# Tail output stores split: seven tiles, one tile as sixteen 8-partition DMAs, four tiles, then a four-tile final store

A Trainium2 kernel in Tile, reviewed for correctness before it was run.

## The reference

~~~python
import numpy as np
def setup_inputs():
    batch, m, k, n = 16, 512, 1024, 768
    return {
        "x": np.random.randn(batch, m, k).astype(np.float32),
        "weight": np.random.randn(k, n).astype(np.float32),
        "scale": np.float32(0.1),
        "add_value": np.random.randn(batch, m, n).astype(np.float32),
    }
def reference(x: np.ndarray, weight: np.ndarray, scale: float,
              add_value: np.ndarray) -> np.ndarray:
    return (scale * np.matmul(x, weight) + add_value).astype(np.float32)
import numpy as _np_drawn
_drawn = setup_inputs
def setup_inputs():
    _np_drawn.random.seed(67363958)
    return _drawn()
~~~

## The kernel before

This version passed the check below.

~~~python
import dataclasses
from contextlib import ExitStack
import concourse.bass as bass
import concourse.tile as tile
from concourse import mybir
from concourse._compat import with_exitstack
P = 128
G = 8
R = 16
X_SLOTS = 16
A_SLOTS = 32
CUT = 512
MM_BUFS = 4
XT_TILES = 4
VA_BUFS = 2
MOVE = 4
AHEAD = 4
HALF_BLOCK, PAST = 64, 4
STREAM = [
    ("w", 0, 4), ("w", 4, 4), ("a", 0, 8),
    ("x", 8, 8), ("a", 8, 8), ("x", 16, 8), ("a", 16, 8), ("x", 24, 8),
    ("a", 24, 8), ("x", 32, 8), ("o", 0, 8), ("o", 8, 8), ("a", 32, 8), ("x", 40, 8),
    ("a", 40, 8), ("x", 48, 8), ("o", 16, 8), ("o", 24, 8), ("a", 48, 4), ("x", 56, 4),
    ("a", 52, 4), ("x", 60, 4), ("a", 56, 8), ("o", 32, 16), ("o", 48, 8),
]
FIRST, LAST = (0, 8), (56, 8)
@with_exitstack
def tile_matmul_scale_add_kernel(
    ctx: ExitStack,
    tc: tile.TileContext,
    x: bass.AP,
    weight: bass.AP,
    scale: float,
    add_value: bass.AP,
    out: bass.AP,
):
    nc = tc.nc
    bf16 = mybir.dt.bfloat16
    fp32 = mybir.dt.float32
    x_f = x.flatten_outer_dims()
    add_f = add_value.flatten_outer_dims()
    out_f = out.flatten_outer_dims()
    M, K = x_f.shape
    _, N = weight.shape
    T = M // P
    KC = K // (2 * P)
    KJ = 2 * KC
    x_v = x_f.rearrange("(g p t) k -> p g t k", p=P, t=R)
    add_v = add_f.rearrange("(g p t) n -> p g t n", p=P, t=R)
    out_v = out_f.rearrange("(g p t) n -> p g t n", p=P, t=R)
    w_v = weight.rearrange("(c p r) n -> p c (r n)", p=P, r=2)
    def rows(view, s, n):
        assert s // R == (s + n - 1) // R
        return view[:, s // R, s % R:s % R + n, :]
    psum = ctx.enter_context(
        tc.tile_pool(name="psum", bufs=1, space=bass.MemoryType.PSUM))
    xs = nc.alloc_sbuf_tensor("xs", [P, X_SLOTS, K], fp32).ap()
    const = ctx.enter_context(tc.tile_pool(name="const", bufs=1))
    ao = const.tile([P, A_SLOTS, N], fp32, name="ao")
    w_bf = const.tile([P, KJ, N], bf16, name="w_bf")
    va = [const.tile([P, MOVE * KC, 4, 64], bf16, name=f"va{i}") for i in range(VA_BUFS)]
    xt = const.tile([P, XT_TILES, KC, P], fp32, name="xt")
    mm = psum.tile([P, MM_BUFS, 1024], fp32, name="mm")
    w_sem = [tc.alloc_semaphore(f"w{i}") for i in range(2)]
    x_sem = [tc.alloc_semaphore(f"x{i}") for i in range(X_SLOTS // MOVE)]
    a_sem, a_late = (tc.alloc_semaphore(n) for n in ("a", "a_late"))
    o_sem = [tc.alloc_semaphore(f"o{i}") for i in range(2)]
    by_act, by_pool, pool_go, turned, casts, done, made = (
        tc.alloc_semaphore(name)
        for name in ("by_act", "by_pool", "pool_go", "turned", "casts", "done", "made"))
    TURNED = MOVE * VA_BUFS
    MADE = TURNED + 2 + MM_BUFS - 2
    def slot(t):
        return (t + G) % A_SLOTS
    def sync_engine(eng):
        loads, stores, known = [], [], {}
        def need(sem, value):
            if known.get(sem, 0) < value:
                eng.wait_ge(sem, value)
                known[sem] = value
        for op, s, n in STREAM:
            last = s + n - 1
            if op == "w":
                dst = ao[:, s:s + n, :].rearrange("p (c r) n -> p c (r n)", r=2)
                move, sem = eng.dma_start(dst, w_v[:, s // 2:(s + n) // 2, :]), w_sem[s // 4]
            elif op == "x":
                k = s % X_SLOTS
                if last >= X_SLOTS:
                    moved = 8 * (last + 1 - X_SLOTS) // MOVE
                    need(by_act, moved)
                    need(by_pool, moved)
                move = eng.dma_start(xs[:, k:k + n, :], rows(x_v, s, n))
                sem = x_sem[k // MOVE]
            elif op == "a":
                if loads and s % G == 0:
                    need(a_sem, 16 * len(loads))
                if slot(s) == 0:
                    need(casts, KJ)
                if s >= A_SLOTS:
                    i = next(j for j, (a, b) in enumerate(stores) if a <= s - A_SLOTS < a + b)
                    need(o_sem[i % 2], 16 * (i // 2 + 1))
                move = eng.dma_start(ao[:, slot(s):slot(s) + n, :], rows(add_v, s, n))
                if s % G:
                    sem = a_late
                else:
                    sem = a_sem
                    loads.append((s, n))
            else:
                i = len(stores)
                if i > 1:
                    need(o_sem[i % 2], 16 * (i // 2))
                need(made, MADE + last + 1)
                move = eng.dma_start(rows(out_v, s, n), ao[:, slot(s):slot(s) + n, :])
                sem = o_sem[i % 2]
                stores.append((s, n))
            move.then_inc(sem, 16)
            if op == "x" and n == 2 * MOVE:
                eng.sem_inc(x_sem[k // MOVE + 1], 16)
    def mover(eng, copy, parity, count, go=None):
        if go is None:
            eng.preload_act_table(mybir.ActivationFunctionType.Copy)
        with eng.Fori(16, 16 * (T // X_SLOTS) + 1, 16) as i:
            for q in range(X_SLOTS // MOVE):
                eng.wait_ge(x_sem[q], i)
                eng.wait_ge(turned, i + (4 * q - 12) if q < 3 else i)
                if go is not None:
                    eng.sem_inc(go, 1)
                k = MOVE * q
                src = xs[:, k:k + MOVE, :].rearrange("p i (c b k) -> p (i c) b k", b=4, k=64)
                for a in (parity, parity + 2):
                    for b in range(4):
                        copy(va[q % VA_BUFS][32 * b:32 * b + 32, :, a, :],
                             src[32 * a:32 * a + 32, :, b, :]).then_inc(count, 1)
    def vector_engine(eng):
        ao_g = ao.rearrange("p (g t) n -> p g t n", t=G)
        def cast_w(s, n):
            eng.wait_ge(w_sem[s // 4], 16)
            eng.tensor_copy(w_bf[:, s:s + n, :], ao[:, s:s + n, :]).then_inc(casts, n)
        def turn(move, half, moves=None):
            if half == 0:
                eng.wait_ge(by_act, moves)
                eng.wait_ge(by_pool, moves)
            q = 2 * half * KC
            eng.transpose(
                xt[:, 2 * half:2 * half + 2, :, :].rearrange("p i c m -> p (i c m)"),
                va[move % VA_BUFS][:, q:q + 2 * KC, :, :].bitcast(fp32).rearrange("p c a k -> p (c a k)"),
            ).then_inc(turned, 2)
        def finish(pair, at, products):
            eng.wait_ge(done, products)
            a = ao_g[:, at, 2 * pair:2 * pair + 2, :]
            q = 2 * (pair % 2)
            eng.scalar_tensor_tensor(
                a, mm[:, q:q + 2, 0:N], float(scale), a,
                op0=mybir.AluOpType.mult, op1=mybir.AluOpType.add).then_inc(made, 2)
        def group(i, at, last):
            eng.wait_ge(a_sem, i)
            for p in range(4):
                if p == 2 and not last:
                    eng.wait_ge(a_late, i)
                finish(p, at, i + (4 * p - 12) if p < 3 else i)
                if p < 2 or not last:
                    turn(1 if p < 2 else 0, p % 2, i + 8 if p == 2 else i)
        cast_w(0, 4)
        cast_w(4, 4)
        turn(0, 0, 8)
        turn(0, 1)
        with eng.Fori(16, 2 * T, 16) as i:
            group(i, bass.ds((i // 16) % (A_SLOTS // G), 1), False)
        eng.addr_align(HALF_BLOCK, offset=PAST)
        s = slot(T - G) // G
        group(2 * T, slice(s, s + 1), True)
    def product(eng, acc, x_j, w_j, j):
        eng.ldweights(x_j, tile_position=(0, 0))
        for n0, n1 in ((0, CUT), (CUT, N)):
            m = eng.add_instruction(mybir.InstMatmult(
                start_tensor_calc=(j == 0), stop_tensor_calc=(j == KJ - 1),
                tile_size=(P, P), tile_position=(0, 0), ldweights=False,
                name=nc.get_next_instruction_name(), engine=eng.engine,
                ins=[eng.lower_ap(w_j[:, n0:n1]), eng.lower_ap(x_j, for_matmul_weights=True)],
                outs=[eng.lower_ap(acc[:, n0:n1])]))
        return m
    def tensor_engine(eng):
        eng.sem_inc(x_sem[1], 16)
        eng.sem_inc(turned, TURNED)
        eng.sem_inc(made, MADE)
        eng.sem_inc(a_late, 16 * (T // G - 2))
        eng.wait_ge(casts, KJ)
        with eng.Fori(TURNED + 2, TURNED + 2 + T, XT_TILES) as i:
            for q in range(XT_TILES):
                if q % 2 == 0:
                    eng.wait_ge(turned, i + q if q else i)
                    eng.wait_ge(made, i + q if q else i)
                for j in range(KJ):
                    x2 = xt[:, q, j // 2, :].bitcast(bf16).rearrange("p (m r) -> p r m", r=2)
                    m = product(eng, mm[:, q, :], x2[:, j % 2, :], w_bf[:, j, :], j)
                if q % 2:
                    m.then_inc(done, 4)
    s, n = FIRST
    place = dataclasses.replace(xs[:, s:s + n, :], dep_tracking_offset=P * X_SLOTS * K)
    first = nc.sync.dma_start(place, rows(x_v, s, n))
    first.then_inc(x_sem[0], 16)
    tc.no_tile_sem_insts.add(first.ins.name)
    with tc.tile_critical(no_gpsimd_drain=True):
        sync_engine(nc.sync)
        mover(nc.scalar, nc.scalar.copy, 0, by_act)
        nc.scalar.addr_align(HALF_BLOCK, offset=PAST)
        mover(nc.gpsimd, nc.gpsimd.tensor_copy, 1, by_pool, pool_go)
        nc.gpsimd.addr_align(HALF_BLOCK, offset=PAST)
        vector_engine(nc.vector)
        tensor_engine(nc.tensor)
    s, n = LAST
    nc.sync.dma_start(rows(out_v, s, n), ao[:, slot(s):slot(s) + n, :])
_INS = ['x', 'weight', 'scale', 'add_value']
_OUTS = [((16, 512, 768), 'float32')]
_NUMBERS = {'scale': 0.10000000149011612}
def kernel(**inputs):
    import numpy as _np
    import concourse.bacc as _bacc
    import concourse.tile as _tile
    from concourse import mybir as _mybir
    from concourse.bass_utils import run_bass_kernel_spmd as _run
    nc = _bacc.Bacc("TRN2", target_bir_lowering=False, num_devices=1)
    arrays, args = {}, []
    for name in _INS:
        if name in _NUMBERS:
            args.append(_NUMBERS[name])
            continue
        a = _np.ascontiguousarray(inputs[name])
        if a.dtype.kind in "iu":
            a = a.astype(_np.int64)
        arrays[f"in_{name}_dram"] = a
        args.append(nc.dram_tensor(f"in_{name}_dram", a.shape, _mybir.dt.from_np(a.dtype), kind="ExternalInput").ap())
    for i, (shape, dtype) in enumerate(_OUTS):
        dt = _mybir.dt.from_np(_np.dtype(dtype))
        args.append(nc.dram_tensor(f"out_{i}_dram", shape, dt, kind="ExternalOutput").ap())
    with _tile.TileContext(nc) as tc:
        tile_matmul_scale_add_kernel(tc, *args)
    r = _run(nc, [arrays], core_ids=[0])
    got = tuple(r.results[0][f"out_{i}_dram"] for i in range(len(_OUTS)))
    return got[0]
~~~

## The change

The change shortens the end of the kernel by storing the last sixteen row tiles in finer pieces. Tiles 48 to 54 go out in one DMA, and tile 55 goes out as sixteen small DMAs of eight partitions four apart. Tiles 56 to 59 leave as soon as half of the last group is finished, so the store after the critical section carries only tiles 60 to 63. The new stores get semaphores of their own, so they need not wait for earlier stores on `o_sem`.

~~~diff
--- before.py
+++ after.py
@@ -20,11 +20,13 @@
     ("w", 0, 4), ("w", 4, 4), ("a", 0, 8),
     ("x", 8, 8), ("a", 8, 8), ("x", 16, 8), ("a", 16, 8), ("x", 24, 8),
     ("a", 24, 8), ("x", 32, 8), ("o", 0, 8), ("o", 8, 8), ("a", 32, 8), ("x", 40, 8),
     ("a", 40, 8), ("x", 48, 8), ("o", 16, 8), ("o", 24, 8), ("a", 48, 4), ("x", 56, 4),
-    ("a", 52, 4), ("x", 60, 4), ("a", 56, 8), ("o", 32, 16), ("o", 48, 8),
+    ("a", 52, 4), ("x", 60, 4), ("a", 56, 8), ("o", 32, 16), ("o", 48, 7),
+    ("few", 55, 1), ("o", 56, 4),
 ]
-FIRST, LAST = (0, 8), (56, 8)
+FIRST, LAST = (0, 8), (60, 4)
+FEW, STEP = 8, 4
 @with_exitstack
 def tile_matmul_scale_add_kernel(
     ctx: ExitStack,
     tc: tile.TileContext,
@@ -64,8 +66,9 @@
     w_sem = [tc.alloc_semaphore(f"w{i}") for i in range(2)]
     x_sem = [tc.alloc_semaphore(f"x{i}") for i in range(X_SLOTS // MOVE)]
     a_sem, a_late = (tc.alloc_semaphore(n) for n in ("a", "a_late"))
     o_sem = [tc.alloc_semaphore(f"o{i}") for i in range(2)]
+    few_sem, end_sem = (tc.alloc_semaphore(name) for name in ("few", "end"))
     by_act, by_pool, pool_go, turned, casts, done, made = (
         tc.alloc_semaphore(name)
         for name in ("by_act", "by_pool", "pool_go", "turned", "casts", "done", "made"))
     TURNED = MOVE * VA_BUFS
@@ -104,8 +107,20 @@
                     sem = a_late
                 else:
                     sem = a_sem
                     loads.append((s, n))
+            elif op == "few":
+                need(made, MADE + last + 1)
+                for p in range(0, P, FEW * STEP):
+                    for q in range(p, p + STEP):
+                        part = slice(q, q + (FEW - 1) * STEP + 1, STEP)
+                        eng.dma_start(rows(out_v, s, n)[part], ao[part, slot(s):slot(s) + n, :]
+                                      ).then_inc(few_sem, 16)
+                continue
+            elif last == T - LAST[1] - 1:
+                need(made, MADE + last + 1)
+                move = eng.dma_start(rows(out_v, s, n), ao[:, slot(s):slot(s) + n, :])
+                sem = end_sem
             else:
                 i = len(stores)
                 if i > 1:
                     need(o_sem[i % 2], 16 * (i // 2))
~~~

## The check

The check is the build for the chip, then a run in the instruction-level simulator with its race detector on. The run must end, and the outputs must be finite and agree with the reference within bounds. The ways it can end:

A. it passes
B. a data race: two accesses to the same memory (SBUF, PSUM or DRAM) that nothing orders
C. a semaphore race: a wait that different increments can meet, or an increment or clear that is not ordered with a wait and can change what the wait sees
D. deadlock or hang: instructions wait on each other for ever, whether the build finds the cycle, the simulator stops, or the run times out
E. NaN or inf turns up in an output or on the way
F. wrong values: finite, but they differ from the reference by more than the check allows
G. a read of memory that was never written or still holds another tile's data, or an access out of bounds
H. the build refuses the kernel: no space, an operand or instruction that the hardware rules do not allow, or a check of the builder such as low-precision accumulation
I. the chip stops the program with an error

## The review, before the run

The change touches only the sync engine's stream, two new semaphores and the last store. With these shapes `T` is 64, `KJ` is 8, `MADE` is 12 and `slot(t)` is `(t + 8) % 32`.

**Coverage of the output.** The stores now cover 0–47 as before, then 48–54, 55, 56–59 and 60–63. All pass the assert in `rows`, since 48–63 share `s // R` = 3. For tile 55, `p` takes 0, 32, 64, 96 and `q` takes `p` to `p + 3`. `slice(q, q + 29, 4)` gives eight partitions, and the four values of `q` fill each block of 32. The largest slice is `slice(99, 128, 4)`, ending at 127. No row is missed or written twice.

**Order between the vector engine and the stores.**
- `made` starts at 12 through `eng.sem_inc(made, MADE)` and rises by 2 per `finish`.
- Store (48,7) waits for 12 + 55 = 67. The count passes from 66 to 68 when tiles 54 and 55 finish, so only that increment can meet the wait.
- The "few" branch waits for 68, the same event.
- Store (56,4) waits for 72, reached after the second `finish` of the last group, which is tiles 58 and 59.
- A threshold that falls between two counts is not new. The movers already wait for 4 on `turned`, which starts with an increment of 8.

**Slots of `ao`.** Store (48,7) reads slots 24–30, "few" reads 31, (56,4) reads 0–3 and the last store reads 4–7. While (56,4) is in flight the vector engine writes only slots 4–7. No later load or `finish` rewrites 24–31 or 0–3, because `("a", 56, 8)` was issued earlier. The vector engine waits for that load through `a_sem` at 128, which is 8 loads times 16.

**Branch selection.** `elif last == T - LAST[1] - 1` tests for 59, which among the "o" entries only (56,4) has. That branch sets `move` and `sem` for the common `move.then_inc(sem, 16)`. The "few" branch adds its own increments and uses `continue`. Neither appends to `stores`, and no later entry looks there.

**Semaphores.** `few_sem` takes 16 × 16 = 256 and `end_sem` takes 16. Nothing waits on either, so sixteen DMAs sharing `few_sem` cannot meet a wait early. The earlier version also left its last two increments on `o_sem` unwaited and passed. (48,7) is store 5 and needs `o_sem[1]` at 32, already known from `("a", 56, 8)`.

**Deadlock.** Every load is issued before the changed entries. The values 67, 68 and 72 are all below the final 76, and no engine waits for the new stores.

**Final store.** It follows the critical section as before and reads a subset of the earlier range. Its ordering after the vector engine's last write is unchanged.

**Stepped partitions.** `ao[part, ...]` steps four partitions in dim 0, and this deserves the least trust. The Trainium skill's page "SBUF — State Buffer" limits dim 0 to a step of one row for compute engines only. Its page "DMA: Bandwidth & Descriptors" says that a DMA takes its partition from dim 0 and warns about later dims that step partitions. Here only dim 0 does so. Both sides have shape [8, 1, 768] with contiguous 3072-byte runs, eight per DMA, and float32 on both ends with no cast. The issuing queue is the sync engine's, which may carry a plain copy. What remains is a builder or tracker that might not accept a partition step.

**Unordered output writes.** The sixteen DMAs write interleaved but disjoint DRAM rows. The earlier stores (0,8) and (8,8) also interleave within each partition's 16 rows and were unordered, so a detector that compared only outer bounds would have objected before.

**Numerics.** No arithmetic changed, and neither the PSUM banks nor the bf16 path is touched.

Chances: A 88%, B 3%, C 2%, D 1%, E 0.5%, F 1.5%, G 1%, H 2.5%, I 0.5%.

Forecast: A.

## The result

The version failed with a semaphore race.

~~~text
SemaphoreRace: Pool (I-515) clears semaphore 110:few from 256 to 0 but is not ordered after these increments of it, which may then land after it:
  SP (I-134) (incremented it to 16)
  SP (I-135) (incremented it to 32)
  SP (I-136) (incremented it to 48)
  SP (I-137) (incremented it to 64)
  SP (I-138) (incremented it to 80)
  SP (I-139) (incremented it to 96)
  SP (I-140) (incremented it to 112)
  SP (I-141) (incremented it to 128)
~~~

## The repair

A later version passed the same check. Against the failing version:

~~~diff
--- before.py
+++ after.py
@@ -15,17 +15,18 @@
 VA_BUFS = 2
 MOVE = 4
 AHEAD = 4
-HALF_BLOCK, PAST = 64, 4
+HALF_BLOCK, PAST, SYNC_AT = 64, 4, 4
 STREAM = [
     ("w", 0, 4), ("w", 4, 4), ("a", 0, 8),
-    ("x", 8, 8), ("a", 8, 8), ("x", 16, 8), ("a", 16, 8), ("x", 24, 8),
-    ("a", 24, 8), ("x", 32, 8), ("o", 0, 8), ("o", 8, 8), ("a", 32, 8), ("x", 40, 8),
-    ("a", 40, 8), ("x", 48, 8), ("o", 16, 8), ("o", 24, 8), ("a", 48, 4), ("x", 56, 4),
-    ("a", 52, 4), ("x", 60, 4), ("a", 56, 8), ("o", 32, 16), ("o", 48, 7),
-    ("few", 55, 1), ("o", 56, 4),
+    ("x", 8, 8), ("a", 8, 8), ("x", 16, 8), ("a", 16, 16), ("x", 24, 8),
+    ("x", 32, 8), ("a+", 16, 16), ("o", 0, 8), ("o", 9, 6), ("a", 32, 8), ("x", 40, 8),
+    ("a", 40, 8), ("x", 48, 8), ("o", 16, 8), ("o", 24, 8), ("a", 48, 8), ("x", 56, 4),
+    ("x", 60, 4), ("a", 56, 8), ("o", 32, 16), ("o", 48, 12),
+    ("o", 60, 4),
 ]
-FIRST, LAST = (0, 8), (60, 4)
-FEW, STEP = 8, 4
+FIRST, ENDING = (0, 8), 48
+PAIR, TURN_AT = slice(8, 16, 7), 2
+BY_POOL = [(122, 6), (0, 98), (98, 24)]
 @with_exitstack
 def tile_matmul_scale_add_kernel(
     ctx: ExitStack,
@@ -63,28 +64,35 @@
     va = [const.tile([P, MOVE * KC, 4, 64], bf16, name=f"va{i}") for i in range(VA_BUFS)]
     xt = const.tile([P, XT_TILES, KC, P], fp32, name="xt")
     mm = psum.tile([P, MM_BUFS, 1024], fp32, name="mm")
+    end_sem = nc.alloc_semaphore("ending")
     w_sem = [tc.alloc_semaphore(f"w{i}") for i in range(2)]
     x_sem = [tc.alloc_semaphore(f"x{i}") for i in range(X_SLOTS // MOVE)]
-    a_sem, a_late = (tc.alloc_semaphore(n) for n in ("a", "a_late"))
+    a_sem = tc.alloc_semaphore("a")
     o_sem = [tc.alloc_semaphore(f"o{i}") for i in range(2)]
-    few_sem, end_sem = (tc.alloc_semaphore(name) for name in ("few", "end"))
+    aside_sem = tc.alloc_semaphore("aside")
     by_act, by_pool, pool_go, turned, casts, done, made = (
         tc.alloc_semaphore(name)
         for name in ("by_act", "by_pool", "pool_go", "turned", "casts", "done", "made"))
     TURNED = MOVE * VA_BUFS
     MADE = TURNED + 2 + MM_BUFS - 2
+    W_AT = A_SLOTS - KJ
     def slot(t):
-        return (t + G) % A_SLOTS
+        return t % A_SLOTS
+    def store_pair(eng, p, n):
+        assert PAIR.stop <= R and PAIR.stop <= A_SLOTS
+        eng.dma_start(out_v[p:p + n, 0, PAIR, :], ao[p:p + n, PAIR, :]).then_inc(aside_sem, 16)
     def sync_engine(eng):
-        loads, stores, known = [], [], {}
+        groups, stores, known = 0, [], {}
         def need(sem, value):
             if known.get(sem, 0) < value:
                 eng.wait_ge(sem, value)
                 known[sem] = value
-        for op, s, n in STREAM:
+        for at, (op, s, n) in enumerate(STREAM):
+            if at == SYNC_AT:
+                eng.addr_align(HALF_BLOCK, offset=PAST, max_nops=0)
             last = s + n - 1
             if op == "w":
-                dst = ao[:, s:s + n, :].rearrange("p (c r) n -> p c (r n)", r=2)
+                dst = ao[:, W_AT + s:W_AT + s + n, :].rearrange("p (c r) n -> p c (r n)", r=2)
                 move, sem = eng.dma_start(dst, w_v[:, s // 2:(s + n) // 2, :]), w_sem[s // 4]
             elif op == "x":
                 k = s % X_SLOTS
@@ -95,46 +103,38 @@
                 move = eng.dma_start(xs[:, k:k + n, :], rows(x_v, s, n))
                 sem = x_sem[k // MOVE]
             elif op == "a":
-                if loads and s % G == 0:
-                    need(a_sem, 16 * len(loads))
-                if slot(s) == 0:
+                if groups:
+                    need(a_sem, 16 * groups)
+                if last == A_SLOTS - 1:
                     need(casts, KJ)
+                if s <= PAIR.start + A_SLOTS <= last:
+                    need(aside_sem, 16 * len(BY_POOL))
                 if s >= A_SLOTS:
-                    i = next(j for j, (a, b) in enumerate(stores) if a <= s - A_SLOTS < a + b)
+                    i = next(j for j, (a, b) in enumerate(stores) if a <= last - 1 - A_SLOTS < a + b)
                     need(o_sem[i % 2], 16 * (i // 2 + 1))
                 move = eng.dma_start(ao[:, slot(s):slot(s) + n, :], rows(add_v, s, n))
-                if s % G:
-                    sem = a_late
-                else:
-                    sem = a_sem
-                    loads.append((s, n))
-            elif op == "few":
-                need(made, MADE + last + 1)
-                for p in range(0, P, FEW * STEP):
-                    for q in range(p, p + STEP):
-                        part = slice(q, q + (FEW - 1) * STEP + 1, STEP)
-                        eng.dma_start(rows(out_v, s, n)[part], ao[part, slot(s):slot(s) + n, :]
-                                      ).then_inc(few_sem, 16)
+                sem = a_sem
+                groups += 1
+            elif op == "a+":
+                need(a_sem, 16 * groups)
+                eng.sem_inc(a_sem, 16 * (n // G - 1))
+                groups += n // G - 1
                 continue
-            elif last == T - LAST[1] - 1:
-                need(made, MADE + last + 1)
-                move = eng.dma_start(rows(out_v, s, n), ao[:, slot(s):slot(s) + n, :])
-                sem = end_sem
             else:
                 i = len(stores)
                 if i > 1:
                     need(o_sem[i % 2], 16 * (i // 2))
                 need(made, MADE + last + 1)
                 move = eng.dma_start(rows(out_v, s, n), ao[:, slot(s):slot(s) + n, :])
-                sem = o_sem[i % 2]
+                sem = o_sem[i % 2] if s < ENDING else end_sem
                 stores.append((s, n))
             move.then_inc(sem, 16)
             if op == "x" and n == 2 * MOVE:
                 eng.sem_inc(x_sem[k // MOVE + 1], 16)
-    def mover(eng, copy, parity, count, go=None):
+    def mover(eng, copy, parity, count, go=None, first=0, turns=T // X_SLOTS):
         if go is None:
             eng.preload_act_table(mybir.ActivationFunctionType.Copy)
-        with eng.Fori(16, 16 * (T // X_SLOTS) + 1, 16) as i:
+        with eng.Fori(16 * (first + 1), 16 * (first + turns) + 1, 16) as i:
             for q in range(X_SLOTS // MOVE):
                 eng.wait_ge(x_sem[q], i)
                 eng.wait_ge(turned, i + (4 * q - 12) if q < 3 else i)
@@ -150,7 +150,7 @@
         ao_g = ao.rearrange("p (g t) n -> p g t n", t=G)
         def cast_w(s, n):
             eng.wait_ge(w_sem[s // 4], 16)
-            eng.tensor_copy(w_bf[:, s:s + n, :], ao[:, s:s + n, :]).then_inc(casts, n)
+            eng.tensor_copy(w_bf[:, s:s + n, :], ao[:, W_AT + s:W_AT + s + n, :]).then_inc(casts, n)
         def turn(move, half, moves=None):
             if half == 0:
                 eng.wait_ge(by_act, moves)
@@ -170,8 +170,6 @@
         def group(i, at, last):
             eng.wait_ge(a_sem, i)
             for p in range(4):
-                if p == 2 and not last:
-                    eng.wait_ge(a_late, i)
                 finish(p, at, i + (4 * p - 12) if p < 3 else i)
                 if p < 2 or not last:
                     turn(1 if p < 2 else 0, p % 2, i + 8 if p == 2 else i)
@@ -180,8 +178,7 @@
         turn(0, 0, 8)
         turn(0, 1)
         with eng.Fori(16, 2 * T, 16) as i:
-            group(i, bass.ds((i // 16) % (A_SLOTS // G), 1), False)
-        eng.addr_align(HALF_BLOCK, offset=PAST)
+            group(i, bass.ds((i // 16 + A_SLOTS // G - 1) % (A_SLOTS // G), 1), False)
         s = slot(T - G) // G
         group(2 * T, slice(s, s + 1), True)
     def product(eng, acc, x_j, w_j, j):
@@ -198,7 +195,6 @@
         eng.sem_inc(x_sem[1], 16)
         eng.sem_inc(turned, TURNED)
         eng.sem_inc(made, MADE)
-        eng.sem_inc(a_late, 16 * (T // G - 2))
         eng.wait_ge(casts, KJ)
         with eng.Fori(TURNED + 2, TURNED + 2 + T, XT_TILES) as i:
             for q in range(XT_TILES):
@@ -210,6 +206,8 @@
                     m = product(eng, mm[:, q, :], x2[:, j % 2, :], w_bf[:, j, :], j)
                 if q % 2:
                     m.then_inc(done, 4)
+    for eng in (nc.scalar, nc.vector):
+        eng.addr_align(HALF_BLOCK, offset=PAST, max_nops=0)
     s, n = FIRST
     place = dataclasses.replace(xs[:, s:s + n, :], dep_tracking_offset=P * X_SLOTS * K)
     first = nc.sync.dma_start(place, rows(x_v, s, n))
@@ -218,13 +216,19 @@
     with tc.tile_critical(no_gpsimd_drain=True):
         sync_engine(nc.sync)
         mover(nc.scalar, nc.scalar.copy, 0, by_act)
-        nc.scalar.addr_align(HALF_BLOCK, offset=PAST)
-        mover(nc.gpsimd, nc.gpsimd.tensor_copy, 1, by_pool, pool_go)
-        nc.gpsimd.addr_align(HALF_BLOCK, offset=PAST)
+        mover(nc.gpsimd, nc.gpsimd.tensor_copy, 1, by_pool, pool_go, 0, TURN_AT)
+        nc.gpsimd.wait_ge(made, MADE + PAIR.stop)
+        for p, n in BY_POOL:
+            store_pair(nc.gpsimd, p, n)
+        nc.gpsimd.addr_align(HALF_BLOCK, offset=PAST, max_nops=0)
+        mover(nc.gpsimd, nc.gpsimd.tensor_copy, 1, by_pool, pool_go, TURN_AT, T // X_SLOTS - TURN_AT)
         vector_engine(nc.vector)
         tensor_engine(nc.tensor)
-    s, n = LAST
-    nc.sync.dma_start(rows(out_v, s, n), ao[:, slot(s):slot(s) + n, :])
+    ctx.close()
+    tc.close()
+    tc.compile()
+    ending = 16 * sum(op == "o" and s >= ENDING for op, s, n in STREAM)
+    nc.sync.wait_ge(end_sem, ending).then_inc(end_sem, -ending)
 _INS = ['x', 'weight', 'scale', 'add_value']
 _OUTS = [((16, 512, 768), 'float32')]
 _NUMBERS = {'scale': 0.10000000149011612}
~~~

## Which parts matter

Each of these was run through the same check:

- only the part of the repair at lines 173 to 184 (from `if p == 2 and not last:`) of the failing version: failed with a data race ("RaceCondition: Single-core race (core 0) / WRITE(ao_61) without proper synchronization with prior op WRITE(ao_61) which is DVE instruction #9, but this WRITE is only synchronized with DVE instructions through #8. The current op is SDMA packets on HWDGE queue of SP (qSPDynamicHW) engines 0,1,2,3,4,5,6,7,8,9,10,11,12,13,14,15 (#9 on engine 0). / Prior Instruction I-294 : DVE TensorScalarPtr out=[dt.float32@ao_61_set:R[DVE_tmp_490][[24576, 128], [1, 1536]]] in=[dt.float32@mm_66_set:[[4096, 128], [1024, 2], [1, 768]], 0.10000000149011612, dt.float32@ao_61_se")

## Why

**The fault.** Two things together leave the increments of `few_sem` open. The new branch issues sixteen DMAs, each ending in `.then_inc(few_sem, 16)`, so the count reaches 16 × 16 = 256. No line of the kernel waits on `few_sem`.

The kernel contains no clear of it either. The message shows one, `Pool (I-515) clears semaphore 110:few from 256 to 0`. The framework most likely emits it for semaphores from `tc.alloc_semaphore`. That is an inference from the code, which has no such line.

The full increment of a DMA is there only once its data has landed, not when SP issues it. SP reaching the end therefore does not place I-134 and the others before the clear on Pool. A wait for 256 on an engine that the clear follows would give that order, and none exists. The checker saw the value 256 in its own timing, but found no chain that forces it.

**Why the version before passed.** It also left increments unwaited: the last one on each `o_sem`, from (32,16) and (48,8). Both DMAs span 128 partitions, and so did the later store after the critical section on the same queue.

The new DMAs have shape [8, 1, 768]. By the Trainium skill's page "DMA: Bandwidth & Descriptors", such a DMA on a hardware queue uses 8 of the 16 engines, and the issuing sequencer writes the other 8 counts itself. A 128-partition DMA uses all 16. The likeliest reading is that the checker lets a later full-width store vouch for earlier full-width ones, but not for these. No run isolates this.

**What the repair does.**
- It deletes the "few" branch and `few_sem`. That removes the reported increments outright.
- `end_sem` now comes from `nc.alloc_semaphore("ending")`. The stores (48,12) and (60,4) raise it to 32. After the context is closed, `nc.sync.wait_ge(end_sem, ending).then_inc(end_sem, -ending)` waits for all 32 and then takes them off on the same engine. This is real ordering, not a silenced check.
- Each `o_sem` is now waited on in full. Store 6 needs `o_sem[0]` at 16 × 3 = 48, and store 5 needs `o_sem[1]` at 32.
- The new narrow DMAs, of 6, 98 and 24 partitions, are waited on by `need(aside_sem, 16 * len(BY_POOL))`, which is 48. Narrow DMAs followed by a full wait passed, though these go out on Pool's queue rather than SP's.

**Not tied to this fault.** The slot rotation (`slot`, `W_AT`), the merged loads and "a+", the removal of `a_late`, the `addr_align` changes and the split of Pool's mover concern other things.

The one partial run took only the lines in and around `group` and failed with a data race on `ao`. There the first loop trip, `i` = 16, uses `(1 + 3) % 4` = 0, slots 0–7, while the old `slot` still puts tiles 0–7 in slots 8–15 and `("a", 24, 8)` writes slots 0–7. Those lines need the new `slot`. The run says nothing of the clear.

**Smallest repair, not run.** After the "few" DMAs are issued, and before the critical section ends, let SP execute `need(few_sem, 256)`. A like wait for `end_sem` at 16 would be prudent. Storing tile 55 together with 48–54 in one 128-partition DMA on `o_sem` would return those tiles to the form that passed; the store on `end_sem` would still be new.

**Not settled.** The message lists eight of the sixteen increments, up to 128. It may be cut short, or the other eight may count as ordered. Nor is it shown whether `end_sem` would have been reported next, or whether width or the lack of any wait is what set `few_sem` apart from `o_sem`.

## On a chip

Probably little harm, but nothing shown proves it. By the skill page on DMA, a semaphore increment lands after every earlier write of the same DMA engine, so a full count of the later 128-partition store would imply that the narrow stores had landed; that the program's end waits for that count is not printed. Were the clear to come first, `few` would keep a nonzero value for whatever uses that semaphore next, while this kernel itself never reads it.

## The review in hindsight

The review missed the fault in its semaphore paragraph: "Nothing waits on either, so sixteen DMAs sharing `few_sem` cannot meet a wait early." The sentence is true of waits, but the review took their absence as safety. The letter C also speaks of clears, and no part of the review asked who resets the semaphore. No line of the kernel waits for the full count of `few_sem`, and the checker found no other order between the listed increments and the clear.

The next step closed the doubt by precedent: "The earlier version also left its last two increments on `o_sem` unwaited and passed." It assumed the cases were alike. Those DMAs had 128 partitions and were followed on the same queue by a 128-partition store. The new ones have 8, though 128-partition stores follow them too.

The review wrote down "[8, 1, 768]" itself, but used it only for the access pattern. It did not apply the rule for how many engines such a DMA uses, which would have shown that the new DMAs differ from the precedent. The review had already found that nothing waits on `few_sem`; reading that as 256 counts left open would have raised the suspicion before any run.

Its work on coverage, slots and `made` thresholds is not contradicted by the result.

## What to carry to other kernels

For every semaphore a change adds, find the wait for its full count as well as its increments: a semaphore that nobody waits on can still race with the clear at the end. A DMA's full count comes at completion, so the issuing engine's program order does not place it before another engine's clear. When an unwaited increment passed before, compare the DMA's shape and what follows it on the queue, and treat that pass as weak evidence; a DMA over fewer partitions may use fewer engines.
